# A change to a kernel

A Trainium2 kernel in raw Bass. Each change is traced through the code before it is run; then its result is given, and at the end why.

## The inputs

From the reference program:

~~~python
D_MODEL = 1024
BATCH = 1
SEQ = 512
DEPTH = 2
N_MIXERS = 2
N_HGRN_LAYERS = (DEPTH + 1) // 2
N_ATTN_LAYERS = DEPTH // 2
HGRN_EXPAND = 128
HGRN_HEADS = D_MODEL // HGRN_EXPAND
HGRN_KEY_DIM = HGRN_EXPAND
HGRN_VAL_DIM = D_MODEL // HGRN_HEADS
HGRN_QK_WIDTH = HGRN_HEADS * HGRN_KEY_DIM
HGRN_V_WIDTH = HGRN_HEADS * HGRN_VAL_DIM
HGRN_IN_WIDTH = 2 * HGRN_QK_WIDTH + 2 * HGRN_V_WIDTH
HGRN_CHUNK = 64
ATTN_HEAD_DIM = 128
DILATED_GROUPS = ((128, 1), (512, 4), (2048, 16))
HEADS_PER_GROUP = 4
N_GROUPS = len(DILATED_GROUPS)
ATTN_HEADS = HEADS_PER_GROUP * N_GROUPS
ATTN_WIDTH = ATTN_HEADS * ATTN_HEAD_DIM
ROPE_THETA = 10000.0
D_FF = ((8 * D_MODEL // 3 + 255) // 256) * 256
NORM_EPS = 1e-6
DEPTH_2 = 1
D_RNN = D_MODEL
RG_HEADS = 4
RG_BLOCK = D_RNN // RG_HEADS
RG_C = 8.0
CONV4_WIDTH = 4
D_CONV = D_MODEL
CONV3_WIDTH = 3
D_FF_2 = ((8 * D_MODEL + 3 * 256 - 1) // (3 * 256)) * 256
PLE_DIM = 256
EPS = 1e-6
W_IN = sum(IN_SPLITS)
_drawn_inputs = setup_inputs
def setup_inputs(seed=0):
    out = dict(first_inputs(seed))
    for name, value in second_inputs(seed + 1).items():
        if name != "x":
            out[name + "_2"] = value
    return out
def setup_inputs(seed=0):
    import zlib
    import numpy as np
    out = dict(_drawn_inputs(seed))
    spreads = {}
    factors = {'hgrn_out_norm': 3.08,
     'b_rg_r_2': 61.482,
     'b_rg_i_2': 32.893,
     'g_ple_2': 7.301,
     'norm_ffn': 3.586,
     'attn_w_qkv': 3.229,
     'attn_w_out': 3.226}
    for name, (base, spread) in spreads.items():
        noise = np.random.default_rng([zlib.crc32(name.encode()), seed]).standard_normal(out[name].shape)
        drawn = base * np.exp(spread * noise) if base else spread * noise
        out[name] = __import__('jax').numpy.asarray(drawn.astype(out[name].dtype))
    for name, factor in factors.items():
        out[name] = (out[name] * factor).astype(out[name].dtype)
    return out
~~~

## The kernel

This version passes the check below. Parts that the changes do not touch are left out, as marked.

~~~python
from contextlib import ExitStack
import numpy as np
import concourse.bass as bass
from concourse import mybir
F32 = mybir.dt.float32
F32R = mybir.dt.float32r
U8 = mybir.dt.uint8
ALU = mybir.AluOpType
ACT = mybir.ActivationFunctionType
AX_X = mybir.AxisListType.X
P = 128
S = 512
DM = 1024
KC = DM // P
DFF = 2816
FT = DFF // P
# ... lines 17 to 21 left out
PANEL = 2048
# ... lines 23 to 25 left out
ATT_SCALE = 128 ** -0.5
MASKED = -1e30
# ... lines 28 to 37 left out
V_ALL = V_C3W + 3 * KC
def panel_plan():
    at, first = 0, {}
    for name, n in (("f", 4), ("q", 4), ("i", 4), ("g", 4), ("hgrn_out", 4),
                    ("up0", FT), ("down0", 12),
# ... lines 43 to 49 stand in the diff
    return first
def group_plan():
    at, first = 0, {}
    for name, n in (("f", 4), ("q", 4), ("i", 4), ("g", 4), ("hgrn_out", 4),
                    ("up0", FT), ("down0", 4),
# ... lines 55 to 68 stand in the diff
STEPS = len(LEVELS) + 1
def mixer_order():
    f, q, i, g = PAN["f"], PAN["q"], PAN["i"], PAN["g"]
    order = [f, q, i, i + 1, i + 2, i + 3]
    for k in range(1, PAIRS):
# ... lines 74 to 85 left out
        self.eng, self.sem, self.base, self.k, self.i, self.per = eng, sem, 0, 0, None, 0
# ... lines 87 to 93 left out
    def link(self, ins):
        self.step(ins)
        self.settle()
# ... lines 97 to 104 left out
def build(nc, wall, x_t, p_t, vecs_d, ident_d, cs_d, lmask_d, amask_d, sel_d, out_t):
    with ExitStack() as ctx:
        UNIT = 4 * S
        def sb(name, shape, dt=F32):
            return ctx.enter_context(nc.sbuf_tensor(name, shape, dt))
        def sem(name):
            return ctx.enter_context(nc.semaphore(name))
        h = sb("h", [P, KC, S])
        raw = sb("raw", [P, 2, PANEL])
# ... lines 114 to 119 stand in the diff
        rstd = sb("rstd", [P, S])
        rstd2 = sb("rstd2", [P, S])
        rcol = sb("rcol", [P, 2 * TT])
        ones = sb("ones", [P, P])
        ident = sb("ident", [P, P])
        vecs = sb("vecs", [P, V_ALL])
        eps = sb("eps", [P, 1])
# ... lines 127 to 132 stand in the diff
        lst = sb("lst", [P, AH, TT])
# ... lines 134 to 140 stand in the diff
        sb("region_a", [P, 2 * FT * S])
        def place(name, where, unit, shape, dt=F32):
            return nc.alloc_sbuf_tensor_at(name, shape, dt, offset=region[where] + int(unit * UNIT))
        u_hi = place("u_hi", "u", 0, [P, KC, S], F32R)
        u_lo = place("u_lo", "u", KC, [P, KC, S], F32R)
        act_hi = place("act_hi", "a", 0, [P, FT, S], F32R)
        act_lo = place("act_lo", "a", FT, [P, FT, S], F32R)
# ... lines 148 to 154 left out
        val = place("val", "a", 28, [P, TT, DM])
        gate = place("gate", "a", 36, [P, 4, S])
# ... lines 157 to 174 left out
        x4_lo = place("x4_lo", "a", 16, [P, KC, S], F32R)
        rr = place("rr", "a", 24, [P, KC, S])
        cc = place("cc", "a", 32, [P, KC, S])
        m2 = place("m2", "a", 8, [P, KC, S])
        m_hi = place("m_hi", "a", 8, [P, KC, S], F32R)
# ... lines 180 to 190 stand in the diff
            return PB[2 * (g % 2)], PB[2 * (g % 2) + 1]
        def token_bank(n_th, t):
            return PB[6 + t] if n_th == 0 and t < 2 else PB[t]
        raw_loaded = [sem("raw_loaded0"), sem("raw_loaded1")]
        x_loaded = [sem(f"x_loaded{j}") for j in range(KC // 2)]
        vecs_loaded = sem("vecs_loaded")
        p_loaded = sem("p_loaded")
# ... lines 198 to 201 left out
        lo_ready = sem("lo_ready")
        panel_done = sem("panel_done")
        group_free = sem("group_free")
# ... lines 205 to 209 left out
        h_ready = sem("h_ready")
        sq_ready = sem("sq_ready")
        sum_added = sem("sum_added")
        ms_ready = sem("ms_ready")
        rstd_ready = sem("rstd_ready")
# ... lines 215 to 219 left out
        u_ready = sem("u_ready")
# ... lines 221 to 233 left out
        pin_ready = sem("pin_ready")
        bin_ready = sem("bin_ready")
        yin_ready = sem("yin_ready")
        act_ready = sem("act_ready")
# ... lines 238 to 292 left out
        lam_exp = sem("lam_exp")
        lb_exp = sem("lb_exp")
        lb_in = sem("lb_in")
        pf_ready = sem("pf_ready")
        sgate_ready = sem("sgate_ready")
# ... lines 298 to 303 stand in the diff
            eng.wait_ge(s, value)
            eng.sem_inc(waits_apart, 1)
        def vec(first, j):
            return vecs[:, first + j:first + j + 1]
        def vec_i(first, i, step, s):
# ... lines 309 to 311 left out
        def decay_at(p, l):
# ... lines 313 to 315 left out
            at = 2 * S - 4 * S // m
            return decay[p % 2][:, at:at + 2 * S // m]
# ... lines 318 to 360 left out
        def _(sp):
            def load_panels(a, b):
                n = (b - a) // 2
                with sp.Fori(0, n) as i:
                    for s in range(2):
                        sp.wait_ge(lo_ready, i * 2 + (a + s - 1))
                        sp.dma_start(raw[:, (a + s) % 2, :], wall[i * 2 + (a + s)]).then_inc(raw_loaded[(a + s) % 2], 16)
                if (b - a) % 2:
                    sp.wait_ge(lo_ready, b - 2)
                    sp.dma_start(raw[:, (b - 1) % 2, :], wall[b - 1]).then_inc(raw_loaded[(b - 1) % 2], 16)
# ... lines 371 to 376 left out
            sp.dma_start(h[:, 0, :], x_v[:, 0, :]).then_inc(x0_loaded, 16)
            sp.dma_start(vecs[:], vecs_d).then_inc(vecs_loaded, 16)
            sp.dma_start(h[:, 1, :], x_v[:, 1, :]).then_inc(x_loaded[0], 16)
            first_weights(1)
            for j in range(1, KC // 2):
                sp.dma_start(h[:, 2 * j:2 * j + 2, :], x_v[:, 2 * j:2 * j + 2, :]).then_inc(x_loaded[j], 16)
                if j == 1:
                    first_weights(2)
            sp.dma_start(raw[:, 1, :], wall[MIX[1]]).then_inc(raw_loaded[1], 16)
            sp.dma_start(ident[:], ident_d).then_inc(const_loaded, 16)
            sp.dma_start(amask[:], amask_d).then_inc(const_loaded, 16)
            sp.dma_start(lmask_f[:], lmask_d).then_inc(const_loaded, 16)
            sp.dma_start(sel[:], sel_d).then_inc(const_loaded, 16)
            for n in range(2, HOUT):
                sp.wait_ge(lo_ready, n - 1)
                sp.dma_start(raw[:, n % 2, :], wall[MIX[n]]).then_inc(raw_loaded[n % 2], 16)
# ... lines 393 to 405 stand in the diff
            sp.wait_ge(out_stored, 16 * len(stores))
        @block.gpsimd
        def _(pool):
            def lo(p, s, i=None):
                q = p if i is None else i * 2 + p
                pool.wait_ge(hi_ready, q + 1)
                for k in range(PANEL // S):
                    c = slice(k * S, (k + 1) * S)
                    ins = nc.gpsimd.tensor_tensor(w_lo[:, s, c], raw[:, s, c], w_hi[:, s, c].bitcast(F32),
                                                  ALU.subtract)
                ins.then_inc(lo_ready, 1)
# ... lines 417 to 423 left out
            def lo_piece(p, a, b):
# ... lines 425 to 430 left out
                if b == 4:
                    ins.then_inc(lo_ready, 1)
# ... lines 433 to 453 left out
            ins.then_inc(lo_ready, 1)
            pool.wait_ge(sum_added, 6)
# ... lines 456 to 461 left out
            for p in range(PAIRS):
# ... lines 463 to 473 left out
                    decays(p + 1)
                    fold_keys(p, 6)
                    lo_piece(9 + 3 * p, 0, 2)
                    fold_keys(p, 7)
                else:
# ... lines 479 to 492 stand in the diff
        def _(act):
            ch = Chain(act, act_chain)
            def af(out, in_, func, **k):
                return nc.scalar.activation(out, in_, func, **k)
            def conv(p, i=None, step=2):
                s = p % 2
                if i is None:
                    act.wait_ge(raw_loaded[s], 16 * (p // 2 + s))
                    if p >= 2:
                        act.wait_ge(panel_done, p - 1)
                else:
                    act.wait_ge(raw_loaded[s], i * (8 * step) + 16 * (p // 2 + s))
                    act.wait_ge(panel_done, i * step + (p - 1))
                af(w_hi[:, s, :], raw[:, s, :], ACT.Copy).then_inc(hi_ready, 1)
            def squares(m, j):
                if m == 7:
                    af(sq8[:, j, :], h[:, j, :], ACT.Square).then_inc(sq_ready, 1)
                    return
                for a in range(2 if m == TWIN else 1):
                    n = SQ0[m] + (2 * j + a if m == TWIN else j)
                    if n >= 2:
                        act.wait_ge(sum_added, n - 1)
                    k = {"scale": vec(GAIN[m], j)} if a else {}
                    af(sq[:, n % 2, :], h[:, j, :], ACT.Square, **k).then_inc(sq_ready, 1)
            def gain_of(m, j):
                return vec(GAIN[m] + (KC if m == TWIN else 0), j)
            def upper(m, j):
# ... lines 520 to 522 left out
                else:
                    act.wait_ge(h_ready, KC * (m - 1 if m <= TWIN else m) + j + 1)
                if m == TWIN and j == 0:
                    act.wait_ge(gains_joined, 1)
                af(u_hi[:, j, :], h[:, j, :], ACT.Copy, scale=gain_of(m, j)).then_inc(uhi_ready, 1)
            def norm_scale(m):
                act.wait_ge(ms_ready, m + 1)
                if m == TWIN:
                    ch.link(af(rstd2[:], MS[:], ACT.Ln, bias=eps[:, 0:1], scale=1.0 / DM))
                    af(rstd2[:], rstd2[:], ACT.Exp, scale=-0.5).then_inc(r4_ready, 1)
                    act.wait_ge(t5_ready, 1)
                    ch.link(af(rstd[:], sq[:, 0, :], ACT.Ln, bias=eps[:, 0:1], scale=1.0 / DM))
                    af(rstd[:], rstd[:], ACT.Exp, scale=-0.5).then_inc(r5_ready, 1)
                    return
                ch.step(af(rstd[:], MS[:], ACT.Ln, bias=eps[:, 0:1], scale=1.0 / DM))
                c = rcol[:, 0:2 * TT if m == 2 else TT]
                if m in (0, 2):
                    ch.step(af(c, PB[5][:, 0:2 * TT if m == 2 else TT], ACT.Ln, bias=eps[:, 0:1], scale=1.0 / DM))
                ch.settle()
                af(rstd[:], rstd[:], ACT.Exp, scale=-0.5).then_inc(rstd_ready, 1)
                if m in (0, 2):
                    ch.link(af(c, c, ACT.Exp, scale=-0.5))
# ... lines 545 to 553 left out
            def ffn(f, m):
                for s in range(2):
# ... lines 556 to 558 left out
                    act.wait_ge(sgin_ready, FT * f + s + 1)
                    af(sq[:, s, :], sq[:, s, :], ACT.Silu).then_inc(sg_ready, 1)
                with act.Fori(0, FT // 2 - 1) as i:
                    for s in range(2):
                        conv(PAN[f"up{f}"] + s + 4, i)
                        act.wait_ge(sgin_ready, i * 2 + (FT * f + s + 3))
# ... lines 565 to 568 left out
            def first_upper(n):
                a, b = FIRST_CUTS[n], FIRST_CUTS[n + 1]
                act.wait_ge(first_loaded[n], 16)
                af(w_hi[:, 0, a * HALF:b * HALF], raw[:, 0, a * HALF:b * HALF], ACT.Copy).then_inc(first_hi, 1)
# ... lines 573 to 580 left out
            act.sem_inc(hi_ready, 1)
# ... lines 582 to 586 left out
            af(lb[:, 0:3, :], lb[:, 0:3, :], ACT.Exp).then_inc(lb_exp, 1)
            af(spl[:, 1, :], spl[:, 1, :], ACT.Exp).then_inc(lam_exp, 1)
# ... lines 589 to 602 left out
            def by_tokens(p0, g, n_th, col, tile):
                conv(p0 + 2)
                for t in range(TT):
                    act.wait_ge(tok_done, TT * n_th + t + 1)
                    ins = af(tile(t), token_bank(n_th, t)[:], ACT.Copy, scale=rcol[:, col + t:col + t + 1])
                    if t % 2:
                        ins.then_inc(group_free, 1)
# ... lines 610 to 623 left out
            def root(hd):
# ... lines 625 to 628 left out
                af(root_of(hd)[:], root_of(hd)[:], ACT.Exp, scale=-0.5).then_inc(orstd_ready, 1)
# ... lines 630 to 660 left out
            def exps(hd):
                act.wait_ge(max_ready, hd + 1)
                r = 4 * (hd % 2)
                for n in range(TT):
# ... lines 665 to 667 left out
                    if hd < GH and n:
                        ins = af(s_ab[1][:, n, :], s_ab[1][:, n, :], ACT.Exp, bias=cols[:, r + 1, n:n + 1],
                                 scale=ATT_SCALE, accum_out=cols[:, r + 3, n:n + 1])
# ... lines 671 to 677 left out
            def halves(g, t):
                for c in range(2):
# ... lines 680 to 682 left out
                    af(rot[64:128, c, :], bank[0:64, :], ACT.Copy).then_inc(rot_ready, 1)
            def values(g, c):
# ... lines 685 to 687 left out
                if c % 2:
                    ins.then_inc(group_free, 1)
                if c == TT - 1:
                    act.wait_ge(group_free, GRP[f"v{g}" if g else "a1"] + (4 if g else 2))
                    act.sem_inc(v_ready, 1)
# ... lines 693 to 696 left out
            def weighted_upper(hd):
                act.wait_ge(prod_ready, hd + 1)
                af(ao_hi[:, hd, :], un[:, hd % 2, :], ACT.Copy).then_inc(aohi_ready, 1)
            for t in range(4):
                act.wait_ge(panel_done, PAN["a0"] + t + 1)
# ... lines 702 to 709 left out
            for g in (1, 2):
                for t in range(4):
                    p, hd = PAN[f"a{g}"] + t, 4 * (g - 1) + t
                    act.wait_ge(panel_done, p + 1)
# ... lines 714 to 732 left out
            af(erow[:], erow[:], ACT.Exp).then_inc(row_exp, 1)
# ... lines 734 to 739 left out
            af(trow[:], trow[:], ACT.Exp, scale=-1.0).then_inc(row_inv, 1)
# ... lines 741 to 759 left out
            for t in range(4):
                for c in range(2):
                    j = 2 * t + c
                    act.wait_ge(rx_scaled, j + 1)
                    af(x4[:, j, :], rx_banks(t)[c][:], ACT.Identity, scale=vec(V_C4W + 3 * KC, j),
                       bias=vec(V_C4B, j)).then_inc(rx_tapped, 1)
                if t < 3:
                    conv(PAN["rx"] + t + 3)
                for j in (2 * t, 2 * t + 1):
                    act.wait_ge(x4_made, j + 1)
                    af(x4_hi[:, j, :], x4[:, j, :], ACT.Copy).then_inc(x4_upper, 1)
# ... lines 771 to 773 left out
            act.wait_ge(group_free, GRP["rg"] + 2)
            for s in range(2):
                for q in range(4):
                    g = GRP["rg"] + 4 * s + q
                    act.wait_ge(gate_done, 4 * s + q + 1)
                    for c in range(2):
# ... lines 780 to 782 left out
                        else:
                            if j >= 2:
                                act.wait_ge(xi_ready, j - 1)
                            af(un[:, c, :], pair(g)[c][:], ACT.Sigmoid, bias=vec(V_BI, j)).then_inc(ig_ready, 1)
                    if s == 0:
                        ins.then_inc(group_free, 1)
                    else:
                        act.wait_ge(ig_ready, 2 * q + 2)
                        act.sem_inc(group_free, 1)
# ... lines 792 to 798 left out
            for j in range(KC):
# ... lines 800 to 802 left out
                af(sq[:, s, :], rr[:, j, :], ACT.Tanh, scale=spl[:, 0, j:j + 1]).then_inc(decay_ready, 1)
                af(asq[:, s, :], rr[:, j, :], ACT.Exp, scale=spl[:, 5, j:j + 1]).then_inc(decay_ready, 1)
                af(rr[:, j, :], rr[:, j, :], ACT.Exp, scale=spl[:, 4, j:j + 1]).then_inc(decay_ready, 1)
                conv(PAN["bg"] + j + 2)
                act.wait_ge(bin_ready, j + 1)
                af(un[:, s, :], un[:, s, :], ACT.Tanh, scale=0.5).then_inc(sgc_ready, 1)
# ... lines 809 to 812 left out
            nc.scalar.preload_act_table(ACT.Gelu_apprx_tanh)
            for j in range(KC):
                s = j % 2
                conv(PAN["yg"] + j + 2)
                act.wait_ge(yin_ready, 2 * j + 2)
                af(sq[:, s, :], sq[:, s, :], ACT.Gelu_apprx_tanh).then_inc(gel_ready, 1)
                af(un[:, s, :], un[:, s, :], ACT.Tanh, scale=0.5).then_inc(gel_ready, 1)
                act.wait_ge(merged_ready, j + 1)
                af(m_hi[:, j, :], un[:, s, :], ACT.Copy, scale=0.5).then_inc(mhi_ready, 1)
# ... lines 822 to 839 stand in the diff
            tt, ts, stt = nc.vector.tensor_tensor, nc.vector.tensor_scalar, nc.vector.scalar_tensor_tensor
            cp = nc.vector.tensor_copy
            def lower(m, j):
                dve.wait_ge(uhi_ready, KC * m + j + 1)
                stt(u_lo[:, j, :], h[:, j, :], vec(GAIN[m] + (KC if m == TWIN else 0), j), u_hi[:, j, :].bitcast(F32),
                    ALU.mult, ALU.subtract).then_inc(u_ready, 1)
            def sums(m, j):
                for a in range(2 if m == TWIN else 1):
                    n = SQ0[m] + (2 * j + a if m == TWIN else j)
                    total = ssq2 if a else ssq
                    dve.wait_ge(sq_ready, n + 1)
                    if j == 0:
                        ins = cp(total[:], sq[:, n % 2, :])
                    else:
                        dve.wait_ge(sum_added, n)
                        ins = tt(total[:], total[:], sq[:, n % 2, :], ALU.add)
                    ins.then_inc(sum_added, 1)
            def residual(p0, g0, per, r, m):
                for q in range(4):
                    dve.wait_ge(panel_done, p0 + per * (q + 1))
                    for c in range(2):
                        j = 2 * q + c
                        tt(h[:, j, :], h[:, j, :], pair(g0 + q)[c][:], ALU.add).then_inc(h_ready, 1)
                    dve.wait_ge(h_ready, KC * r + 2 * q + 2)
                    dve.sem_inc(group_free, 1)
# ... lines 865 to 868 left out
            def scaled_pair(g, tiles, ready, before):
                for c in range(2):
                    tt(tiles[c], pair(g)[c][:], rstd[:], ALU.mult).then_inc(ready, 1)
                dve.wait_ge(ready, before + 2)
                dve.sem_inc(group_free, 1)
            def ffn(f, r, m):
                dve.wait_ge(rstd_ready, m + 1)
                with dve.Fori(0, FT // 2) as i:
                    ch.enter(i, 4)
                    for s in range(2):
                        g = GRP[f"up{f}"] + s
                        dve.wait_ge(panel_done, i * 2 + (PAN[f"up{f}"] + s + 1))
                        tt(sq[:, s, :], pair(g)[0][:], rstd[:], ALU.mult).then_inc(sgin_ready, 1)
                        tt(un[:, s, :], pair(g)[1][:], rstd[:], ALU.mult).then_inc(group_free, 1)
                        dve.wait_ge(group_free, i * 2 + (g + 3))
                        dve.wait_ge(sg_ready, i * 2 + (FT * f + s + 1))
                        ch.link(tt(un[:, s, :], un[:, s, :], sq[:, s, :], ALU.mult))
                        ch.link(cp(act_hi[:, i * 2 + s, :], un[:, s, :]))
# ... lines 887 to 892 stand in the diff
                lower(0, j)
            row = [vecs[:, V_LB + KC * k:V_LB + KC * (k + 1)] for k in range(3)]
            lam = vecs[:, V_LAM:V_LAM + KC]
            ch.link(tt(lb[:, 3, :], row[0], row[1], ALU.max))
            ch.link(tt(lb[:, 3, :], lb[:, 3, :], row[2], ALU.max))
            for k in range(3):
                ins = tt(lb[:, k, :], row[k], lb[:, 3, :], ALU.subtract)
            ins.then_inc(lb_in, 1)
            ch.link(ts(spl[:, 2, :], lam, -1.0, None, ALU.mult))
            ch.link(ts(spl[:, 0, :], spl[:, 2, :], 0.0, None, ALU.max))
# ... lines 903 to 905 left out
            twin = vecs[:, GAIN[TWIN] + KC:GAIN[TWIN] + 2 * KC]
            tt(twin, vecs[:, GAIN[TWIN]:GAIN[TWIN] + KC], twin, ALU.mult).then_inc(gains_joined, 1)
# ... lines 908 to 913 left out
            dve.wait_ge(rstd_ready, 1)
            def both_scaled(n, t, ready, before):
# ... lines 916 to 919 left out
                dve.sem_inc(group_free, 1)
            def forget_in(p):
                dve.wait_ge(panel_done, at_f(p) + 1)
# ... lines 923 to 932 left out
            def keys(p):
# ... lines 934 to 936 left out
                ts(key[p % 2][:], forget[:], -1.0, 1.0, ALU.mult, ALU.add).then_inc(key_ready, 1)
            def query_in(p):
                dve.wait_ge(panel_done, at_q(p) + 1)
# ... lines 940 to 954 left out
            def gate_in(p):
                n = at_g(p)
                dve.wait_ge(panel_done, n + 1)
# ... lines 958 to 984 left out
            def head_out(hd):
                dve.wait_ge(orstd_ready, hd + 1)
                stt(un[:, 0, :], tail_bank(hd)[:], vec(V_HG, 0), root_of(hd)[:], ALU.mult, ALU.mult).then_inc(on_ready, 1)
# ... lines 988 to 991 left out
                tt(o_lo[:, hd, :], un[:, 1, :], o_hi[:, hd, :].bitcast(F32), ALU.subtract).then_inc(oh_ready, 1)
# ... lines 993 to 1017 left out
            cp(lmask[:], lmask_f[:]).then_inc(masks_ready, 1)
# ... lines 1019 to 1112 left out
            dve.sem_inc(mrow_ready, 1)
# ... lines 1114 to 1120 left out
            dve.sem_inc(sums_ready, 1)
# ... lines 1122 to 1127 left out
            tt(trow[:], trow[:], lrow[:, 2, :], ALU.add).then_inc(row_sum, 1)
# ... lines 1129 to 1131 left out
            def weighted(hd):
# ... lines 1133 to 1136 left out
                tt(un[:, hd % 2, :], o_raw[:, hd, :], factor_bank(hd)[:], ALU.mult).then_inc(prod_ready, 1)
# ... lines 1138 to 1152 left out
            dve.sem_inc(rstd_ready, 1)
            def rx_scale(t):
                dve.wait_ge(panel_done, PAN["rx"] + t + 1)
                for c in range(2):
                    b = rx_banks(t)[c][:]
                    tt(b, b, rstd[:], ALU.mult).then_inc(rx_scaled, 1)
            def rx_taps(t):
# ... lines 1160 to 1174 left out
                if t < 2:
                    dve.sem_inc(group_free, 1 if t else 3)
            def x4_lower(t):
                for j in (2 * t, 2 * t + 1):
                    dve.wait_ge(x4_upper, j + 1)
                    tt(x4_lo[:, j, :], x4[:, j, :], x4_hi[:, j, :].bitcast(F32), ALU.subtract).then_inc(x4_ready, 1)
# ... lines 1181 to 1187 left out
            for j in range(KC):
                s, g = j % 2, GRP["cx"] + j
                b, w = pair(g)[0], V_C3W + j
                dve.wait_ge(panel_done, PAN["cx"] + j + 1)
                ch.step(tt(sq[:, s, :], pair(g)[1][:], ssq2[:], ALU.mult))
                stt(h[:, j, :], h[:, j, :], vec(GAIN[TWIN], j), rstd2[:], ALU.mult, ALU.mult).then_inc(h_ready, 1)
# ... lines 1194 to 1197 left out
                stt(cc[:, j, 1:S], b[:, 0:S - 1], vec(w + KC, 0), cc[:, j, 1:S], ALU.mult, ALU.add)\
                    .then_inc(group_free, 1)
            for j in range(KC):
                dve.wait_ge(ig_ready, j + 1)
                tt(x4[:, j, :], x4[:, j, :], un[:, j % 2, :], ALU.mult).then_inc(xi_ready, 1)
            dve.wait_ge(xi_ready, KC)
            dve.wait_ge(panel_done, PAN["bg"])
# ... lines 1205 to 1209 left out
            for j in range(KC):
                s, g = j % 2, GRP["bg"] + j
                dve.wait_ge(decay_ready, 3 * j + 3)
                stt(m2[:, j, :], asq[:, s, :], 1.0, sq[:, s, :], ALU.add, ALU.mult).then_inc(m2_ready, 1)
                dve.wait_ge(panel_done, PAN["bg"] + j + 1)
                tt(un[:, s, :], pair(g)[1][:], rstd[:], ALU.mult).then_inc(bin_ready, 1)
                tt(gel[:, s, :], pair(g)[0][:], rstd[:], ALU.mult).then_inc(group_free, 1)
                if j >= 4:
                    scan(j - 4)
                dve.wait_ge(group_free, g + 3)
# ... lines 1220 to 1222 left out
            for j in range(KC):
                s, g = j % 2, GRP["yg"] + j
                dve.wait_ge(panel_done, PAN["yg"] + j + 1)
                tt(sq[:, s, :], pair(g)[0][:], rstd[:], ALU.mult).then_inc(yin_ready, 1)
                tt(un[:, s, :], pair(g)[1][:], rstd[:], ALU.mult).then_inc(yin_ready, 1)
                dve.wait_ge(yin_ready, 2 * j + 2)
                dve.sem_inc(group_free, 1)
# ... lines 1230 to 1232 left out
                ch.link(stt(un[:, s, :], un[:, s, :], 1.0, sq[:, s, :], ALU.add, ALU.mult))
                ch.link(tt(un[:, s, :], un[:, s, :], rr[:, j, :], ALU.mult))
                tt(un[:, s, :], un[:, s, :], cc[:, j, :], ALU.add).then_inc(merged_ready, 1)
                dve.wait_ge(mhi_ready, j + 1)
                stt(m_lo[:, j, :], un[:, s, :], 0.5, m_hi[:, j, :].bitcast(F32), ALU.mult, ALU.subtract)\
                    .then_inc(mg_ready, 1)
# ... lines 1239 to 1268 stand in the diff
                return nc.tensor.matmul(out, lhsT, rhs, start=start, stop=stop, skip_group_check=True)
# ... lines 1270 to 1276 stand in the diff
                pe.wait_ge(hi_ready, at(p + 1, i, pstep))
                if first:
                    pe.wait_ge(group_free, at(g + 1, i, gstep))
                for n, k in enumerate(ks):
                    if m is not None and n == nk // 2 and norm_at is None:
                        norm(m)
                    if inputs is not None:
                        pe.wait_ge(inputs[0], inputs[1] + k + 1)
                    for c in range(2):
                        mm(banks[c][:], w[0][:, n, c * P:(c + 1) * P], x_hi[:, k, :], first and n == 0, False)
                        mm(banks[c][:], w[0][:, n, c * P:(c + 1) * P], x_lo[:, k, :], False, False)
                if norm_at is not None:
                    norm(m)
                pe.wait_ge(lo_ready, at(p + 1, i, pstep))
                for c in range(2):
# ... lines 1292 to 1297 stand in the diff
                pe.wait_ge(group_free, 1)
                for k in range(KC):
                    if k in FIRST_CUTS:
                        pe.wait_ge(first_hi, FIRST_CUTS.index(k) + 1)
                    pe.wait_ge(u_ready, k + 1)
                    for c in range(2):
                        mm(pair(0)[c][:], w[0][:, k, c * P:(c + 1) * P], u_hi[:, k, :], k == 0, False)
                        mm(pair(0)[c][:], w[0][:, k, c * P:(c + 1) * P], u_lo[:, k, :], False, False)
                pe.wait_ge(lo_ready, 1)
                for c in range(2):
                    for k in range(KC):
                        ins = mm(pair(0)[c][:], w[1][:, k, c * P:(c + 1) * P], u_hi[:, k, :], False, k == KC - 1)
                ins.then_inc(panel_done, 1)
            def project(name, n, x_hi, x_lo, m=None):
                first = 0
                if m is not None:
                    first = 2
                    panel(PAN[name], GRP[name], x_hi, x_lo, inputs=(u_ready, KC * m))
                    panel(PAN[name] + 1, GRP[name] + 1, x_hi, x_lo, m=m)
                if n - first <= 2:
                    for t in range(first, n):
                        panel(PAN[name] + t, GRP[name] + t, x_hi, x_lo)
                else:
                    with pe.Fori(0, (n - first) // 2) as i:
                        for s in range(2):
                            panel(PAN[name] + first + s, GRP[name] + first + s, x_hi, x_lo, i)
# ... lines 1324 to 1331 left out
            def by_tokens(p0, g, n_th, tile_of, beside=None):
                for s in range(2):
# ... lines 1334 to 1336 left out
                    pe.wait_ge(lo_ready, p + 1)
                    for t in range(TT):
                        if s == 0 and t % 2 == 0 and (n_th or t):
                            pe.wait_ge(group_free, g + t // 2 + 1)
                        for n in range(4):
                            k = 4 * s + n
                            for a, (x, v) in enumerate(((u_hi, w[0]), (u_lo, w[0]), (u_hi, w[1]))):
# ... lines 1344 to 1347 left out
                        if (s, t) == (0, TT - 1):
                            ins.then_inc(panel_done, 1)
                        elif t == TT - 1:
                            pe.wait_ge(tok_done, TT * (n_th + 1))
                            pe.sem_inc(panel_done, 1)
                        if beside:
# ... lines 1354 to 1360 stand in the diff
                        ins = mm(MS[:], ones[:], sq8[:, j, :], False, j == KC - 1)
                    ins.then_inc(ms_ready, 1)
                    return
                pe.wait_ge(sum_added, SQ0[m] + (2 * KC if m == TWIN else KC))
                ins = mm(MS[:], ones[:], ssq[:])
                if m == TWIN:
                    ins = mm(PB[5][:], ones[:], ssq2[:])
                if m in (0, 2):
                    for t in range(TT):
                        ins = mm(PB[5][:, t:t + 1], near(ssq, t), ones[:, 0:1])
                if m == 2:
                    for t in range(TT):
                        ins = mm(PB[5][:, TT + t:TT + t + 1], far(ssq, t), ones[:, 0:1])
                ins.then_inc(ms_ready, 1)
# ... lines 1375 to 1381 left out
            pe.sem_inc(group_free, 2)
# ... lines 1383 to 1389 left out
            def k_step(n, k, x_hi, x_lo):
                w = [t[:, n % 2, :].rearrange("p (k c) -> p k c", c=HALF) for t in (w_hi, w_lo)]
                if k == 0:
                    pe.wait_ge(lo_ready, n + 1)
                    pe.wait_ge(group_free, n + 1)
# ... lines 1395 to 1398 left out
                if k == KC - 1:
                    ins.then_inc(panel_done, 1)
# ... lines 1401 to 1583 left out
            pe.wait_ge(group_free, GRP["attn_out"] + 2)
# ... lines 1585 to 1600 left out
            for t in range(4):
                if t == 3:
                    pe.wait_ge(t5_ready, 1)
                panel(PAN["rx"] + t, GRP["rx"] + min(t, 1), u_hi, u_lo, banks=rx_banks(t), m=TWIN if t == 1 else None,
                      inputs=None if t else (u_ready, KC * TWIN))
            project("cx", KC, u_hi, u_lo)
            for s in range(2):
                p = PAN["rg"] + s
                w = [t[:, p % 2, :].rearrange("p (k c) -> p k c", c=HALF) for t in (w_hi, w_lo)]
                pe.wait_ge(lo_ready, p + 1)
                for q in range(4):
                    g = GRP["rg"] + 4 * s + q
                    pe.wait_ge(group_free, g + 1)
                    pe.wait_ge(x4_ready, 2 * q + 2)
                    for c in range(2):
                        for n in range(2):
                            k = 2 * q + n
                            for a, (v, x) in enumerate(((w[0], x4_hi), (w[0], x4_lo), (w[1], x4_hi))):
                                ins = mm(pair(g)[c][:], v[:, k, c * P:(c + 1) * P], x[:, k, :],
                                         n == 0 and a == 0, n == 1 and a == 2)
                    ins.then_inc(gate_done, 1)
                pe.wait_ge(gate_done, 4 * s + 4)
                pe.sem_inc(panel_done, 1)
            project("bg", KC, u_hi, u_lo)
# ... lines 1625 to 1631 stand in the diff
            pe.wait_ge(pf_ready, 1)
            for q in range(4):
                g = GRP["ple"] + q
                pe.wait_ge(group_free, g + 1)
                for c in range(2):
                    j = 2 * q + c
                    for k in range(2):
                        for a, (v, x) in enumerate(((w[0], p_hi), (w[0], p_lo), (w[1], p_hi))):
# ... lines 1640 to 1645 stand in the diff
def _panel(w, ks, cols):
    t = np.asarray(w).reshape(-1, P, w.shape[-1])[list(ks)][:, :, cols]
    t = t.transpose(1, 0, 2).reshape(P, -1)
    return np.pad(t, ((0, 0), (0, PANEL - t.shape[1])))
def _panels(i):
# ... lines 1651 to 1670 left out
    up2, down2 = ffn(i["w_gate_up_2"][0], i["w_down_2"][0])
# ... lines 1672 to 1688 left out
def _constants():
# ... lines 1690 to 1697 left out
    amask = np.stack([np.where(m, 0.0, MASKED) for m in am] + [lm[0].astype(np.float64)], axis=1)
# ... lines 1699 to 1701 left out
    return np.eye(P, dtype=np.float32), cs.astype(np.float32), lmask, amask.astype(np.float32), sel
def kernel(**inputs):
# ... lines 1704 to 1706 left out
    ident, cs, lmask, amask, sel = _constants()
# ... lines 1708 to 1719 left out
~~~

## The check

Each version is built for the chip and then run in the instruction-level simulator with its race detector on. The run must end, and the outputs must be finite and agree with the reference within bounds. A version can fail by a data race, a semaphore race, a deadlock, NaN or inf, wrong values, a read of memory that it has not written, or a refusal by the build. The simulator fills memory that was never written with NaN and refuses most reads of bytes that still belong to an earlier tile.

## Change 1, to the kernel above

~~~diff
--- before.py
+++ after.py
@@ -43,7 +43,7 @@
                     ("a0", 6), ("a1", 4), ("a2", 4), ("v1", 2), ("v2", 2), ("attn_out", 8),
                     ("up1", FT), ("down1", 12),
                     ("rx", 4), ("cx", 8), ("rg", 2), ("bg", 8), ("yg", 8), ("rg_out", 4),
-                    ("up2", FT), ("down2", 12), ("gate", 4), ("ple", 1)):
+                    ("up2", FT), ("down2", 12), ("ple", 1), ("gate", 4)):
         first[name] = at
         at += n
     first["end"] = at
@@ -55,14 +55,14 @@
                     ("a0", 6), ("a1", 4), ("a2", 4), ("v1", 2), ("v2", 2), ("attn_out", 4),
                     ("up1", FT), ("down1", 4),
                     ("rx", 4), ("cx", 8), ("rg", 8), ("bg", 8), ("yg", 8), ("rg_out", 4),
-                    ("up2", FT), ("down2", 4), ("gate", 4), ("ple", 4)):
+                    ("up2", FT), ("down2", 4), ("ple", 4), ("gate", 4)):
         first[name] = at
         at += n
     return first
 SQ0 = [KC * m for m in range(5)] + [KC * (m + 1) for m in range(5, 8)]
 GAIN = [V_NORM + KC * m for m in range(5)] + [V_NORM + KC * (m + 1) for m in range(5, 8)]
 TWIN = 4
-OUT_SPLIT = 5
+OUT_SPLIT = 6
 PAN = panel_plan()
 GRP = group_plan()
 PAIRS = HG // 2
@@ -114,6 +114,7 @@
         w_hi = sb("w_hi", [P, 2, PANEL], F32R)
         w_lo = sb("w_lo", [P, 2, PANEL], F32R)
         sq = sb("sq", [P, 2, S])
+        region = {"un": (nc.sbuf_base + 31) // 32 * 32}
         un = sb("un", [P, 2, S])
         ssq = sb("ssq", [P, S])
         ssq2 = sb("ssq2", [P, S])
@@ -127,6 +128,7 @@
         lb = sb("lb", [P, 6, KC])
         spl = sb("spl", [P, 6, KC])
         lmask = sb("lmask", [P, len(LEVELS) + 1, P], U8)
+        region["amask"] = (nc.sbuf_base + 31) // 32 * 32
         amask = sb("amask", [P, 4, P])
         sel = sb("sel", [GH, GH, P])
         mst = sb("mst", [P, AH, TT])
@@ -134,7 +136,6 @@
         cols = sb("cols", [P, 8, TT])
         k_endt, state = (t[:, 0:3 * P].rearrange("p (c d) -> p c d", d=P) for t in (ssq, ssq2))
         sb("pad", [P, 16])
-        region = {}
         region["u"] = (nc.sbuf_base + 31) // 32 * 32
         sb("region_u", [P, 2 * KC * S])
         region["a"] = (nc.sbuf_base + 31) // 32 * 32
@@ -180,11 +181,11 @@
         m_lo = place("m_lo", "a", 16, [P, KC, S], F32R)
         asq = place("asq", "a", 40, [P, 2, S])
         gel = place("gel", "a", 42, [P, 2, S])
-        sq8 = place("sq8", "u", 0, [P, KC, S])
-        sgate = place("sgate", "a", 0, [P, KC, S])
-        pf = place("pf", "a", 8, [P, 2, S])
-        p_hi = place("p_hi", "a", 10, [P, 2, S], F32R)
-        p_lo = place("p_lo", "a", 12, [P, 2, S], F32R)
+        side = place("side", "a", 0, [P, KC, S])
+        sgate = place("sgate", "a", 8, [P, KC, S])
+        sq8 = place("sq8", "a", 16, [P, KC, S])
+        p_hi = place("p_hi", "amask", 0, [P, 2, S], F32R)
+        p_lo = place("p_lo", "un", 0, [P, 2, S], F32R)
         PB = [ctx.enter_context(nc.psum_tensor(f"bank{i}", [P, S], F32)) for i in range(8)]
         MS = PB[4]
         def pair(g):
@@ -298,6 +299,8 @@
         gate_done = sem("gate_done")
         side_done = sem("side_done")
         gained = sem("gained")
+        last_half = sem("last_half")
+        rstd_out = sem("rstd_out")
         out_ready = sem("out_ready")
         out_ready_pool = sem("out_ready_pool")
         def wait_apart(eng, s, value):
@@ -393,13 +396,17 @@
             load_panels(HOUT, PAN["a0"] + 2)
             sp.wait_ge(panel_done, PAN["a0"])
             sp.dma_start(cs[:], cs_d).then_inc(cs_loaded, 16)
-            load_panels(PAN["a0"] + 2, PAN["gate"] + 2)
-            sp.wait_ge(panel_done, PAN["gate"])
-            sp.dma_start(pf[:], p_t.rearrange("(k p) s -> p k s", p=P)).then_inc(p_loaded, 16)
-            load_panels(PAN["gate"] + 2, PAN["end"])
+            load_panels(PAN["a0"] + 2, PAN["down2"] + 4)
+            sp.wait_ge(act_ready, 3 * FT)
+            sp.dma_start(un[:], p_t.rearrange("(k p) s -> p k s", p=P)).then_inc(p_loaded, 16)
+            load_panels(PAN["down2"] + 4, PAN["ple"])
+            for p in range(PAN["ple"], PAN["end"]):
+                at = PAN["end"] - 1 if p == PAN["ple"] else p - 1
+                sp.wait_ge(lo_ready, p - 1)
+                sp.dma_start(raw[:, p % 2, :], wall[at]).then_inc(raw_loaded[p % 2], 16)
             out_v = out_t.rearrange("(k p) s -> p k s", p=P)
-            stores = ((out_ready, 0, 2), (out_ready_pool, 5, 6), (out_ready, 2, 4), (out_ready_pool, 6, 7),
-                      (out_ready, 4, 5), (out_ready_pool, 7, 8))
+            stores = ((out_ready, 0, 2), (out_ready_pool, 6, 7), (out_ready, 2, 4), (out_ready_pool, 7, 8),
+                      (out_ready, 4, 5), (out_ready, 5, 6))
             for ready, a, b in stores:
                 sp.wait_ge(ready, b - (OUT_SPLIT if a >= OUT_SPLIT else 0))
                 sp.dma_start(out_v[:, a:b, :], h[:, a:b, :]).then_inc(out_stored, 16)
@@ -479,14 +486,8 @@
                     for l in range(3, STEPS):
                         fold_keys(p, l)
             lo_panels(HOUT + 1, PAN["end"])
-            for j in range(1, KC - 2):
-                pool.wait_ge(sq_ready, SQ0[7] + j + 1)
-                if j > 1:
-                    pool.wait_ge(sum_added, SQ0[7] + j - 1)
-                nc.gpsimd.tensor_tensor(ssq[:], ssq[:] if j > 1 else sq8[:, 0, :], sq8[:, j, :], ALU.add)\
-                    .then_inc(sum_added, 1)
             pool.wait_ge(gained, KC)
-            pool.wait_ge(rstd_ready, 8)
+            pool.wait_ge(rstd_out, 1)
             for j in range(OUT_SPLIT, KC):
                 nc.gpsimd.tensor_tensor(h[:, j, :], h[:, j, :], rstd[:], ALU.mult).then_inc(out_ready_pool, 1)
         @block.scalar
@@ -822,18 +823,29 @@
             residual(PAN["rg_out"], 1, 5)
             ffn(2, 5)
             for q in range(4):
-                if PAN["gate"] + q + 2 < PAN["end"]:
+                act.wait_ge(side_done, q + 1)
+                for c in range(2):
+                    ins = af(side[:, 2 * q + c, :], pair(GRP["ple"] + q)[c][:], ACT.Copy)
+                ins.then_inc(group_free, 1)
+            conv(PAN["gate"] + 1)
+            norm_scale(6)
+            for q in range(4):
+                if q < 2:
                     conv(PAN["gate"] + q + 2)
-                if q == 0:
-                    norm_scale(6)
                 for c in range(2):
                     j = 2 * q + c
                     act.wait_ge(pin_ready, j + 1)
                     af(sgate[:, j, :], sgate[:, j, :], ACT.Sigmoid).then_inc(sgate_ready, 1)
-            for j in range(KC):
-                act.wait_ge(h_ready, KC * 7 + j + 1)
-                squares(7, j)
-            norm_scale(7)
+                if q == 3:
+                    nc.scalar.preload_act_table(ACT.Ln)
+                for j in (2 * q, 2 * q + 1):
+                    act.wait_ge(h_ready, KC * 7 + j + 1)
+                    squares(7, j)
+            act.wait_ge(ms_ready, 8)
+            ch.link(af(rstd[:], MS[:], ACT.Ln, bias=eps[:, 0:1], scale=1.0 / DM))
+            af(MS[:], rstd[:], ACT.Exp, scale=-0.5).then_inc(rstd_ready, 1)
+            act.wait_ge(rstd_ready, 8)
+            af(rstd[:], rstd[:], ACT.Exp, scale=-0.5).then_inc(rstd_out, 1)
         @block.vector
         def _(dve):
             ch = Chain(dve, dve_chain)
@@ -887,6 +899,10 @@
                         tt(act_lo[:, i * 2 + s, :], un[:, s, :], act_hi[:, i * 2 + s, :].bitcast(F32),
                            ALU.subtract).then_inc(act_ready, 1)
                 ch.leave(FT // 2)
+                if f == 2:
+                    dve.wait_ge(p_loaded, 16)
+                    ch.link(cp(p_hi[:], un[:]))
+                    tt(p_lo[:], un[:], p_hi[:].bitcast(F32), ALU.subtract).then_inc(pf_ready, 1)
                 residual(PAN[f"down{f}"], GRP[f"down{f}"], 3, r, m + 1)
             dve.wait_ge(vecs_loaded, 16)
             for j in range(KC):
@@ -1239,30 +1255,44 @@
             dve.wait_ge(h_ready, 5 * KC)
             residual(PAN["rg_out"], GRP["rg_out"], 1, 5, 5)
             ffn(2, 6, 5)
+            def gated(j):
+                dve.wait_ge(sgate_ready, j + 1)
+                ch.link(tt(sgate[:, j, :], sgate[:, j, :], side[:, j, :], ALU.mult))
+                tt(h[:, j, :], h[:, j, :], sgate[:, j, :], ALU.add).then_inc(h_ready, 1)
+            def last_gain(j):
+                ts(h[:, j, :], h[:, j, :], vec(GAIN[7], j), None, ALU.mult).then_inc(gained, 1)
             dve.wait_ge(rstd_ready, 7)
             for q in range(4):
-                dve.wait_ge(panel_done, PAN["gate"] + q + 1)
-                scaled_pair(GRP["gate"] + q, (sgate[:, 2 * q, :], sgate[:, 2 * q + 1, :]), pin_ready, 2 * q)
-                if q == 1:
-                    dve.wait_ge(p_loaded, 16)
-                    ch.link(cp(p_hi[:], pf[:]))
-                    tt(p_lo[:], pf[:], p_hi[:].bitcast(F32), ALU.subtract).then_inc(pf_ready, 1)
-            for q in range(4):
-                dve.wait_ge(side_done, q + 1)
-                dve.wait_ge(sgate_ready, 2 * q + 2)
+                g = GRP["gate"] + q
                 for c in range(2):
                     j = 2 * q + c
-                    ch.link(tt(un[:, c, :], sgate[:, j, :], pair(GRP["ple"] + q)[c][:], ALU.mult))
-                    if c:
-                        dve.sem_inc(group_free, 1)
-                    tt(h[:, j, :], h[:, j, :], un[:, c, :], ALU.add).then_inc(h_ready, 1)
-            for j in reversed(range(KC)):
+                    if q == 3 and c == 0:
+                        dve.wait_ge(last_half, 1)
+                    else:
+                        dve.wait_ge(panel_done, PAN["gate"] + q + 1)
+                    tt(sgate[:, j, :], pair(g)[c][:], rstd[:], ALU.mult).then_inc(pin_ready, 1)
+                dve.wait_ge(pin_ready, 2 * q + 2)
+                dve.sem_inc(group_free, 1)
+                for j in (2 * q, 2 * q + 1):
+                    gated(j)
+                if q == 3:
+                    break
+                for j in (2 * q, 2 * q + 1):
+                    dve.wait_ge(sq_ready, SQ0[7] + j + 1)
+                    if j == 0:
+                        ins = cp(ssq[:], sq8[:, j, :])
+                    else:
+                        dve.wait_ge(sum_added, SQ0[7] + j)
+                        ins = tt(ssq[:], ssq[:], sq8[:, j, :], ALU.add)
+                    ins.then_inc(sum_added, 1)
+                    last_gain(j)
+            for j in (KC - 2, KC - 1):
                 dve.wait_ge(sq_ready, SQ0[7] + j + 1)
-                ts(h[:, j, :], h[:, j, :], vec(GAIN[7], j), None, ALU.mult).then_inc(gained, 1)
+                last_gain(j)
             dve.wait_ge(gained, KC)
             dve.wait_ge(rstd_ready, 8)
             for j in range(OUT_SPLIT):
-                tt(h[:, j, :], h[:, j, :], rstd[:], ALU.mult).then_inc(out_ready, 1)
+                tt(h[:, j, :], h[:, j, :], MS[:], ALU.mult).then_inc(out_ready, 1)
         @block.tensor
         def _(pe):
             def mm(out, lhsT, rhs, start=True, stop=True):
@@ -1270,7 +1300,7 @@
             def at(c, i, step):
                 return c if i is None else i * step + c
             def panel(p, g, x_hi, x_lo, i=None, pstep=2, gstep=2, ks=tuple(range(KC)), first=True, last=True,
-                      inputs=None, m=None, banks=None, norm_at=None):
+                      inputs=None, m=None, banks=None, norm_at=None, half_done=None):
                 s, nk = p % 2, len(ks)
                 banks = banks or pair(g)
                 w = [t[:, s, :].rearrange("p (k c) -> p k c", c=HALF) for t in (w_hi, w_lo)]
@@ -1292,6 +1322,8 @@
                     for n, k in enumerate(ks):
                         ins = mm(banks[c][:], w[1][:, n, c * P:(c + 1) * P], x_hi[:, k, :], False,
                                  last and n == nk - 1)
+                    if c == 0 and half_done is not None:
+                        ins.then_inc(half_done, 1)
                 ins.then_inc(panel_done, 1)
             def first_panel():
                 w = [t[:, 0, :].rearrange("p (k c) -> p k c", c=HALF) for t in (w_hi, w_lo)]
@@ -1354,7 +1386,7 @@
                             beside(s, t)
             def norm(m):
                 if m == 7:
-                    pe.wait_ge(sum_added, SQ0[m] + KC - 3)
+                    pe.wait_ge(sum_added, SQ0[m] + KC - 2)
                     mm(MS[:], ones[:], ssq[:], True, False)
                     for j in (KC - 2, KC - 1):
                         pe.wait_ge(sq_ready, SQ0[m] + j + 1)
@@ -1625,7 +1657,6 @@
             project("yg", KC, u_hi, u_lo)
             residual("rg_out", m_hi, m_lo, (0, KC), (mg_ready, 0))
             ffn(2, 5)
-            project("gate", 4, u_hi, u_lo, 6)
             p = PAN["ple"]
             w = [t[:, p % 2, :].rearrange("p (k c) -> p k c", c=DM) for t in (w_hi, w_lo)]
             pe.wait_ge(lo_ready, p + 1)
@@ -1640,6 +1671,12 @@
                             ins = mm(pair(g)[c][:], v[:, k, j * P:(j + 1) * P], x[:, k, :],
                                      k == 0 and a == 0, k == 1 and a == 2)
                 ins.then_inc(side_done, 1)
+            pe.wait_ge(side_done, 4)
+            pe.sem_inc(panel_done, 1)
+            norm(6)
+            panel(PAN["gate"], GRP["gate"], u_hi, u_lo, inputs=(u_ready, KC * 6))
+            for q in range(1, 4):
+                panel(PAN["gate"] + q, GRP["gate"] + q, u_hi, u_lo, half_done=last_half if q == 3 else None)
             norm(7)
 def _tiles(v):
     return np.asarray(v).reshape(-1, P).T
~~~

### Trace

1. Hunks in order.
- The panel and group plans put `ple` before `gate`. `OUT_SPLIT` is 6.
- `region["un"]` and `region["amask"]` are recorded. `p_lo` lies over `un`, `p_hi` over `amask`. `side`, `sgate` and `sq8` sit in region a at units 0, 8 and 16. `pf` is gone.
- New semaphores are `last_half` and `rstd_out`.
- SP loads p into `un` after `act_ready`, remaps the last five panels, and reorders the stores.
- Pool loses its sums and waits on `rstd_out`.
- ACT copies side products out of PSUM and increments `group_free`, interleaves sigmoid and squares, and writes the final scale into `MS` and then `rstd`.
- DVE splits p in `ffn(2)`, does the gate work per pair, the sums, and the final scaling from `MS`.
- PE runs ple, then norm 6, then gate with `half_done`.

2. Panel indices. Let B = `PAN["ple"]`, so gate is B+1..B+4 and end is B+5. The loop gives p=B → wall[B+4], p=B+1 → wall[B], p=B+4 → wall[B+3]. That matches a host order left at gate, then ple (host packing is left out and not in the diff). The wait `lo_ready, p - 1` equals the one in `load_panels`, so a raw slot is reloaded only after the lo of p-2.

3. Conversions. The old code entered this part with B and B+1 converted, since it started at `conv(PAN["gate"] + 2)` with gate=B. Now `conv(PAN["gate"] + 1)` is B+2, and q=0,1 give B+3 and B+4. `conv(B+2)` waits for `panel_done` ≥ B+1, supplied by `pe.sem_inc(panel_done, 1)` after `side_done` 4. The eight side copies precede that conv on ACT, so PE can enter ple groups 2 and 3. No cycle.

4. Does the p load deadlock or overwrite `un`? SP first loads up to down2+3, which needs lo of down2+1, hence `panel_done` ≥ down2: all up2 panels are done. Then `act_ready` ≥ 66 comes from DVE before its `p_loaded` wait. The 66th increment follows the last read of `un`. `cp(p_hi, un)` is linked before `tt(p_lo, un, p_hi)`, an in-place subtraction at identical addresses. `un` is not used later, because `gated` works in `sgate`. Ordered.

5. `p_hi` takes 4096 bytes: `amask` is 2048, and `sel` adds GH*512 (GH is left out; 4 heads per group would give 2048). Anything past it would be `mst`, like `amask` and `sel` attention data. Attention ends several panels earlier, and its results have passed through DVE.

6. Region a. `side` overwrites `act_hi` tiles 0..7 after `side_done` 1. The Trainium skill's TensorE page states that matmuls complete in program order, so the down2 reads are over. `sgate` covers tiles 8..15; `sq8` covers 16..21 and two of `act_lo`. Both come later still. `sq8` no longer overlaps `u_hi`, which the last gate panel reads.

7. Gate loop by hand. q=0: DVE writes `sgate` 0,1 and ACT applies Sigmoid; gated 0,1 raises `h_ready` to 58; ACT squares give `sq_ready` 66; DVE sums to `sum_added` 66. q=2 ends at 70 = `SQ0[7] + KC - 2`. At q=3, `last_half` rises on the last c=0 matmul and DVE reads that bank while PE writes the other one. PE adds `sq8` 6 and 7 directly. ACT's squares at q wait only on the `gated` results of the same q. No deadlock.

8. Final scale. ACT writes `rstd` by a linked Ln, then Exp into `MS`, an fp32 ACT write to PSUM, which is legal. It waits `rstd_ready` 8 before overwriting `rstd`. DVE takes one PSUM input for h 0..5. Pool waits for `rstd_out` and uses SBUF `rstd` for 6,7. Store waits are: pool 1, 2; DVE 2, 4, 5, 6. All are reachable.

9. Who increments `group_free` around the ple groups? Let G = `GRP["ple"]`. A value of g+1 lets PE enter group g; it means groups up to g-2 are freed, as `pe.sem_inc(group_free, 2)` gives the base. DVE frees G-2 and G-1 in `residual(down2)`: `dve.wait_ge(h_ready, KC * r + 2 * q + 2)`, then `dve.sem_inc(group_free, 1)`. ACT now frees G with `ins.then_inc(group_free, 1)` after `act.wait_ge(side_done, q + 1)`.

10. Is ACT's first increment behind DVE's increment for G-1? `side_done` 1 needs PE through `group_free` ≥ G+1, which is G-2 freed, not G-1. The other PE waits are `pf_ready`, raised before the residual, and `lo_ready` B+1, whose conv waits for `raw_loaded` and `panel_done` B-1. None follows DVE's last `sem_inc`.

11. ACT's own earlier waits: `upper(6, 7)` waits for `h_ready` 56, raised by the residual add, one step before DVE's `sem_inc`. `squares(6, 7)` has n=63 and waits for `sum_added` 62, the sums j=0..5, which need not come after the q=3 increment. Lines 865 to 868 and the ACT residual are left out, so a hidden order cannot be excluded.

12. Consequence: PE's wait for G+1 is `group_free` ≥ G+2. From G+1 it can be met by DVE's increment for G-1 or by ACT's for G, and nothing printed orders the two. Bank data would survive, since `h_ready` 56 shows that the adds out of PSUM completed before ACT goes on. The semaphore itself is still ambiguous. At an earlier DVE-to-ACT handover, ACT has `act.wait_ge(group_free, GRP["rg"] + 2)` before its first increment; here no `GRP["ple"] + 2` wait stands.

13. The handover back, ACT to DVE at gate: DVE waits for `rstd_ready` 7, which ACT raises after all eight side copies. ACT is a strict FIFO by the Trainium skill's TensorE page, so this one is ordered. `sum_added` has only DVE behind it now, `rstd_out` only ACT.

14. Weighing. Indices, aliases, the p load, the gate loop and the last scaling all close. The remaining fault is the unordered pair of `group_free` increments at the down2-to-ple handover. It is present on every schedule as an ambiguity, though values would come out right. The forecast is a semaphore race, with doubt left for the unseen residual lines.

Verdict before the run: it fails with a semaphore race (chance of passing: 36 in 100).

### Result

The version failed with a semaphore race.

~~~text
SemaphoreRace: Activation (I-1831) increments semaphore 114:group_free from 162 to 163 and is not ordered after PE (I-9742)'s wait for it >= 162, which can be met by DVE (I-3919) (incremented it to 162) and also by this update: on hardware the wait may pass after either.
~~~

## Trying a fix

Step 12 found it. `GRP["ple"]` is 160, so PE's wait for 162 belongs to group 161; DVE's last `residual` increment reaches 162 and ACT's first side-copy increment makes 163. ACT must wait for `GRP["ple"] + 2` first, which orders its increment after all the counted ones.

~~~diff
--- before.py
+++ after.py
@@ -823,4 +823,5 @@
             residual(PAN["rg_out"], 1, 5)
             ffn(2, 5)
+            act.wait_ge(group_free, GRP["ple"] + 2)
             for q in range(4):
                 act.wait_ge(side_done, q + 1)
~~~

ACT can increment only after DVE's increment to 162, so PE's waits no longer have two possible sources. DVE reaches 162 with only `down2` panels and its own `h_ready`, neither of which needs a side copy, so no cycle appears. The later return to DVE rests on ACT's order before `rstd_ready` 7. A second fault hidden behind the first, in aliasing or in the return to DVE, remains the main doubt. Chance of passing: 84 in 100.

The patched version passed the check.

The run confirms that one wait removes the race and that nothing else in the change fails the check; the patched version was not run on a chip. The patch cures the fault. It holds the first two side copies, as well as the increment, until DVE has made its last residual increment. The forecast's "only `down2` panels and its own `h_ready`" is false: `dve.wait_ge(p_loaded, 16)` also stands before that residual, and lines 865 to 868 of the residual are left out. The p load needs no side copy, and the passing run shows that no cycle follows.

## Why change 1 failed

The rule, borne out by the message and the passing run: an increment that a wait does not count but that could also meet it must be ordered after that wait, or after the increments that the wait counts. Before the change DVE freed the groups of down2, gate and ple alike, so its own program order kept these increments apart.

A chip would likely keep its data. `upper(6, 7)` waits for `h_ready` 56, after the adds read group 159's banks, and ACT must have run it before the side copies, though that call is left out. The message says that on hardware the wait may pass after either; it claims no wrong data.

The trace in hindsight. The verdict was right. Steps 9 to 12 decided it: step 12's G+1 and G+2 are 161 and 162, the values on which the race turns. Step 11 admits that ACT's residual is left out, and step 12's claim that bank data survives rests on that unseen call. Step 13 closes the way back from ACT to DVE; the patched version passed with no further wait there, which agrees with it. The first run stopped at the race and left the aliases `sgate` and `sq8`, the gate loop and the final scaling untested. The patched version keeps all the aliases, the p load and the final scaling, `p_hi` over `amask` from step 5 included, and passed the check.

To carry over. When a change hands the incrementing of a shared counting semaphore from one engine to another, check, in both directions of the handover, that the new engine's first increment is ordered after the old engine's last one, or after every wait that does not count it. A wait for the old engine's last value supplies that order where no other wait does.
